# A change to a kernel

A Trainium2 kernel in Tile. Each change is traced through the code before it is run; then its result is given, and at the end why.

## The inputs

From the reference program:

~~~python
D_MODEL = 1024
BATCH = 1
SEQ = 512
DEPTH = 1
CTX_LEN = 256
GRID_W = 64
CONV_W = 1024
CONV_K = 31
LRU_W = 1024
LRU_HEADS = 16
LRU_HD = LRU_W // LRU_HEADS
LRU_CONV_K = 4
LRU_PAD = ((LRU_CONV_K - 1) // 2, LRU_CONV_K // 2)
LRU_C = 8.0
FFN_W = 2560
FFN_K = 3
N_MOD = 6
EPS = 1e-6
IN_W = 2 * CONV_W + 2 * LRU_W + 2 * D_MODEL
SPLIT_IN = (2 * CONV_W, 2 * CONV_W + LRU_W, 2 * CONV_W + 2 * LRU_W)
kernel_name = 'hybrid_conformer_rglru_prefix_dit'
_drawn_inputs = setup_inputs
def setup_inputs(seed: int = 0) -> dict:
    key = jax.random.key(seed)
    ks = jax.random.split(key, 32)
    def nrm(k, shape, scale):
        return jax.random.normal(k, shape, jnp.float32) * scale
    def gain(k, shape):
        return 1.0 + 0.05 * jax.random.normal(k, shape, jnp.float32)
    u = jax.random.uniform(ks[21], (DEPTH, 2, LRU_W), jnp.float32, minval=0.9, maxval=0.999)
    a = u ** (1.0 / LRU_C)
    lam = jnp.log(a) - jnp.log1p(-a)
    return {
        'x': nrm(ks[0], (BATCH, SEQ, D_MODEL), 1.0),
        'c': nrm(ks[1], (BATCH, D_MODEL), 1.0),
        'ctx': nrm(ks[2], (BATCH, CTX_LEN, D_MODEL), 1.0),
        'c_ctx': nrm(ks[3], (D_MODEL,), 1.0),
        'w_ada': nrm(ks[4], (DEPTH, D_MODEL, N_MOD * D_MODEL), 0.5 * D_MODEL ** -0.5),
        'b_ada': nrm(ks[5], (DEPTH, N_MOD * D_MODEL), 0.02),
        'g_pre_mix': gain(ks[6], (DEPTH, D_MODEL)),
        'g_post_mix': gain(ks[7], (DEPTH, D_MODEL)),
        'g_pre_ffn': gain(ks[8], (DEPTH, D_MODEL)),
        'g_post_ffn': gain(ks[9], (DEPTH, D_MODEL)),
        'w_in': nrm(ks[10], (DEPTH, D_MODEL, IN_W), D_MODEL ** -0.5),
        'dw_conv': nrm(ks[11], (DEPTH, CONV_K, CONV_W), CONV_K ** -0.5),
        'ln_conv_g': gain(ks[12], (DEPTH, CONV_W)),
        'ln_conv_b': nrm(ks[13], (DEPTH, CONV_W), 0.02),
        'w_proj_conv': nrm(ks[14], (DEPTH, CONV_W, D_MODEL), CONV_W ** -0.5),
        'lru_conv_w': nrm(ks[15], (DEPTH, LRU_CONV_K, LRU_W), LRU_CONV_K ** -0.5),
        'lru_conv_b': nrm(ks[16], (DEPTH, LRU_W), 0.02),
        'w_rgate': nrm(ks[17], (DEPTH, 2, LRU_HEADS, LRU_HD, LRU_HD), LRU_HD ** -0.5),
        'b_rgate': nrm(ks[18], (DEPTH, 2, LRU_W), 0.02),
        'w_igate': nrm(ks[19], (DEPTH, 2, LRU_HEADS, LRU_HD, LRU_HD), LRU_HD ** -0.5),
        'b_igate': nrm(ks[20], (DEPTH, 2, LRU_W), 0.02),
        'lru_lambda': lam,
        'w_proj_lru': nrm(ks[22], (DEPTH, LRU_W, D_MODEL), LRU_W ** -0.5),
        'w_out': nrm(ks[23], (DEPTH, D_MODEL, D_MODEL), D_MODEL ** -0.5),
        'w_up': nrm(ks[24], (DEPTH, D_MODEL, 2 * FFN_W), D_MODEL ** -0.5),
        'dw_ffn': nrm(ks[25], (DEPTH, FFN_K, FFN_K, 2 * FFN_W), 1.0 / FFN_K),
        'w_down': nrm(ks[26], (DEPTH, FFN_W, D_MODEL), FFN_W ** -0.5),
    }
def setup_inputs(seed=0):
    import zlib
    import numpy as np
    out = dict(_drawn_inputs(seed))
    spreads = {}
    factors = {'g_pre_mix': 3.248,
     'g_post_mix': 3.648,
     'g_pre_ffn': 2.975,
     'g_post_ffn': 3.782,
     'ln_conv_g': 24.687,
     'ln_conv_b': 59.267,
     'lru_conv_b': 2.753,
     'b_rgate': 26.615,
     'b_igate': 23.385}
    for name, (base, spread) in spreads.items():
        noise = np.random.default_rng([zlib.crc32(name.encode()), seed]).standard_normal(out[name].shape)
        drawn = base * np.exp(spread * noise) if base else spread * noise
        out[name] = __import__('jax').numpy.asarray(drawn.astype(out[name].dtype))
    for name, factor in factors.items():
        out[name] = (out[name] * factor).astype(out[name].dtype)
    return out
~~~

## The kernel

This version passes the check below. Parts that the changes do not touch are left out, as marked.

~~~python
from contextlib import ExitStack
import concourse.bass as bass
import concourse.tile as tile
from concourse import mybir
from concourse._compat import with_exitstack
from concourse.masks import make_identity
F32 = mybir.dt.float32
F32R = mybir.dt.float32r
AF = mybir.ActivationFunctionType
ALU = mybir.AluOpType
PSUM = bass.MemoryType.PSUM
D = 1024
NB = 8
T = 512
TC = 256
TA = T + TC
FW = 20
# ... lines 18 to 24 stand in the diff
_n = 0
for _name, _w in _COLS:
    _OFF[_name] = (_n, _w)
# ... lines 28 to 34 stand in the diff
    es.enter_context(tc.manual_schedule())
    const = es.enter_context(tc.tile_pool(name="const", bufs=1))
    ring = es.enter_context(tc.tile_pool(name="ring", bufs=1))
    tmp = es.enter_context(tc.tile_pool(name="tmp", bufs=4))
    st = es.enter_context(tc.tile_pool(name="st", bufs=4))
    pa = es.enter_context(tc.tile_pool(name="pa", bufs=1))
    pd = es.enter_context(tc.tile_pool(name="pd", bufs=1))
    es_g = ExitStack()
    pg = es_g.enter_context(tc.tile_pool(name="pg", bufs=1))
    ps_cv = es.enter_context(tc.tile_pool(name="ps_cv", bufs=2, space=PSUM))
    ps_mm = es.enter_context(tc.tile_pool(name="ps_mm", bufs=2, space=PSUM))
    P = const.tile([128, NP], F32, name="P")
    nc.sync.dma_start(out=P, in_=par)
    def col(name, i=0, n=None):
        o, w = _OFF[name]
        return P[:, o + i:o + (w if n is None else i + n)]
    idn = const.tile([128, 128], F32, name="idn")
    make_identity(nc, idn)
    ones = const.tile([128, 128], F32, name="ones")
# ... lines 54 to 58 left out
    def mm2(name):
        return ps_mm.tile([128, 1024], F32, tag="mm2", name=name)
    def mm1(name):
        return ps_mm.tile([128, 512], F32, tag="mm1", name=name)
    turn = [0]
    def mm_any(name):
        turn[0] += 1
        return mm1(name) if turn[0] % 2 else mm2(name)[:, 0:512]
    def cv_tile(name):
        return ps_cv.tile([128, 512], F32, tag="cv", name=name)
    def t_tile(name):
        return tmp.tile([128, 512], F32, tag="t", name=name)
    seq, index, raws, ready, pos = [], {}, {}, {}, {"dma": 0, "cvt": 0}
    def queue(key, src, shape, dst=None, raw=False):
        index[key] = len(seq)
        seq.append((src, shape, dst, raw))
    def dma_to(i):
        while pos["dma"] < min(len(seq), i + 1):
            n = pos["dma"]
            src, shape, _, _ = seq[n]
            if n < 5:
                raws[n] = pq.tile([128] + shape, F32, tag="wa", bufs=10, name="raw")
            else:
                raws[n] = ring.tile([128] + shape, F32, tag="raw", bufs=3, name="raw")
            nc.sync.dma_start(out=raws[n], in_=src)
            pos["dma"] += 1
    def cvt_to(i):
        while pos["cvt"] < min(len(seq), i + 1):
            n = pos["cvt"]
            dma_to(n)
            _, shape, dst, raw = seq[n]
            if raw:
                ready[n] = raws.pop(n)
            else:
                if dst is None:
                    hl = (ring.tile([128] + shape, F32R, tag="whi", bufs=4, name="whi"),
                          ring.tile([128] + shape, F32R, tag="wlo", bufs=4, name="wlo"))
                else:
                    hl = dst()
                t = raws.pop(n)
                S.activation(out=flat(hl[0]), in_=flat(t), func=AF.Copy)
                G.tensor_sub(flat(hl[1]), flat(t), flat(hl[0]))
                ready[n] = hl
            pos["cvt"] += 1
    def W(key, look=2, ahead=2):
        i = index[key]
        cvt_to(i + look)
        dma_to(i + look + ahead)
        return ready[i]
    def mm3(o, lh, ll, rh, rl, first, last):
        PE.matmul(o, lh, rh, start=first, stop=False)
        PE.matmul(o, lh, rl, start=False, stop=False)
        PE.matmul(o, ll, rh, start=False, stop=last)
    def split(src, hi, lo, eng=None):
        S.activation(out=hi, in_=src, func=AF.Copy)
        (eng or V).tensor_sub(lo, src, hi)
    def block(ps, w, rh, rl, ks=range(NB)):
        hi, lo = w
        for k in ks:
            mm3(ps, hi[:, k, :], lo[:, k, :], rh[:, k, :], rl[:, k, :], k == 0, k == NB - 1)
    def rstd_of(ss, name):
        sd = st.tile([128, 1], F32, tag="sd", name="sd" + name)
        S.activation(out=sd, in_=ss, func=AF.Sqrt, scale=1.0 / D, bias=EPS)
        r = st.tile([128, 1], F32, tag="rs", name="rs" + name)
        V.reciprocal(r, sd)
        return r
    es_r = ExitStack()
    ph = es_r.enter_context(tc.tile_pool(name="ph", bufs=1, side="right", reuse_waits="tile"))
    es_q = ExitStack()
    pq = es_q.enter_context(tc.tile_pool(name="pq", bufs=1, side="right", reuse_waits="tile"))
    xs = pg.tile([128, 4, D], F32, tag="g", name="xs")
    xnT = pd.tile([128, NB, T], F32, tag="d", name="xnT")
    Ahi = pa.tile([128, NB, T], F32R, name="Ahi")
    Alo = pa.tile([128, NB, T], F32R, name="Alo")
    chi = ph.tile([128, NB, TC], F32R, name="chi")
    clo = ph.tile([128, NB, TC], F32R, name="clo")
    xcT = pq.tile([128, NB, TC], F32, name="xcT")
# ... lines 136 to 146 stand in the diff
        if b + 1 < NB:
            queue(("g", b + 1), win[9 + b], wb)
# ... lines 149 to 166 stand in the diff
        queue(("wo", k), wout[128 * k:128 * k + 128, :], [D], lambda k=k: wo_dst(k))
    for i in range(FW):
        for s in range(2):
            queue(("up", i, s), wup[i + FW * (1 - s)], wb, (lambda s=s: up_dst(s)) if i == 2 else None)
        if i == 3 or i >= 4 and i % 2 == 0:
            j = 0 if i == 3 else (i - 2) // 2
            queue(("dn", j), wdn[0, j], [2, 512])
    queue(("dn", 9), wdn[0, 9], [2, 512])
    def norm_a(src_rows, slot, junk):
        nc.sync.dma_start(out=slot, in_=src_rows)
        ss = st.tile([128, 1], F32, tag="ss", name="ss")
        S.activation(out=junk, in_=slot, func=AF.Square, accum_out=ss)
        r = rstd_of(ss, "x")
        V.tensor_scalar(out=slot, in0=slot, scalar1=r, scalar2=None, op0=ALU.mult)
    def norm_b(slot, dst):
        for h in range(2):
            ps = cv_tile("tp_ps")
            for k in range(4):
                PE.transpose(ps[:, 128 * k:128 * k + 128], slot[:, 512 * h + 128 * k:512 * h + 128 * k + 128], idn)
            V.tensor_copy(dst[:, 4 * h:4 * h + 4, :], ps.rearrange("p (k t) -> p k t", k=4))
    sT = const.tile([128, NB, 32], F32, name="sT")
# ... lines 188 to 193 stand in the diff
        if t:
            norm_b(xs[:, t - 1, :], xnT[:, :, 128 * t - 128:128 * t])
    adl = const.tile([128, 48], F32, name="adl")
    adc = const.tile([128, 16], F32, name="adc")
    gsl = const.tile([128, 8], F32, name="gsl")
    gsc = const.tile([128, 8], F32, name="gsc")
    wq = {}
    def ada_load(q):
        for k2 in range(4):
            wq[q, k2] = pq.tile([128, 2, 512], F32, tag="wa", bufs=10, name="wa")
            nc.sync.dma_start(out=wq[q, k2], in_=wadq[q, :, 2 * k2:2 * k2 + 2, :])
    adp = {}
    def ada_mm(q):
        adp[q] = big = cv_tile("ada_ps")
        acc = big[:, 0:128]
# ... lines 209 to 214 left out
        adp[q] = big, t_tile("R")
        V.tensor_copy(adp[q][1][:, 0:128], acc)
    def ada_h(q):
        big, R = adp[q]
        tp = big[:, 128:256]
        PE.transpose(tp, R[:, 0:128], idn)
        tv = tp.rearrange("p (m j v) -> p m j v", m=2, j=2)
        for v, dst, gs in ((0, adl, gsl), (1, adc, gsc)):
            V.tensor_add(dst[:, 0:16].rearrange("p (m b) -> p m b", m=2)[:, :, 2 * q:2 * q + 2], tv[:, :, :, v],
                         col("b_ada", 0, 16).rearrange("p (m b) -> p m b", m=2)[:, :, 2 * q:2 * q + 2])
            V.scalar_tensor_tensor(out=gs[:, 2 * q:2 * q + 2], in0=dst[:, 8 + 2 * q:10 + 2 * q], scalar=1.0,
                                   in1=col("g_pre_mix", 2 * q, 2), op0=ALU.add, op1=ALU.mult)
            if v == 0:
                hs = []
                for k in (2 * q, 2 * q + 1):
                    h = t_tile("h")
                    V.tensor_scalar(out=h, in0=xnT[:, k, :], scalar1=gsl[:, k:k + 1], scalar2=adl[:, k:k + 1],
                                    op0=ALU.mult, op1=ALU.add)
# ... lines 233 to 238 stand in the diff
    n_glu = [0]
    def gate_act(ps):
        t = t_tile("tg")
        S.activation(out=t, in_=ps, func=AF.Tanh, scale=0.5)
        return t
    def gate_mul(t, ps, dst):
        V.scalar_tensor_tensor(out=dst, in0=t, scalar=1.0, in1=ps, op0=ALU.add, op1=ALU.mult)
    def glu_mul(t, ps, b):
        gate_mul(t, ps, glu[:, b, 15:15 + T])
        n_glu[0] = b + 1
    psA, psC = mm2("xr_ps"), mm2("vg_ps")
    psB = [mm1("g_ps"), mm1("v_ps")]
    first = [(("xr", 0), psA[:, 0:512]), (("g", 0), psB[0]), (("v", 0), psB[1]),
             (("g", 1), psC[:, 512:1024]), (("v", 1), psC[:, 0:512])]
    def firsts(bl, qs):
        for q in qs:
            for n in bl:
                key, ps = first[n]
                block(ps, ready[index[key]], Ahi, Alo, (2 * q, 2 * q + 1))
    ada_load(0)
    dma_to(1)
    ada_load(1)
    dma_to(4)
    ada_load(2)
    ada_load(3)
    dma_to(7)
    cvt_to(1)
    ada_mm(0)
# ... lines 267 to 298 stand in the diff
    firsts((0, 1), (1,))
    ada_mm(2)
    firsts((2,), (1,))
# ... lines 302 to 334 stand in the diff
            while n_glu[0] < b0 + 2:
                yield False
            cv = {}
            for b in (b0, b0 + 1):
                cv[b] = cv_tile("cv31")
                V.tensor_scalar(out=cv[b], in0=glu[:, b, 15:15 + T], scalar1=col("dw31", 31 * b + 15, 1), scalar2=None,
                                op0=ALU.mult)
                yield True
            for k in [i for i in range(1, 31) if i != 15] + [0]:
                for b in (b0, b0 + 1):
                    V.scalar_tensor_tensor(out=cv[b] if k else glu[:, b, 0:T], in0=glu[:, b, k:k + T],
                                           scalar=col("dw31", 31 * b + k, 1), in1=cv[b], op0=ALU.mult, op1=ALU.add)
# ... lines 347 to 358 left out
    def fill(n):
        for _ in range(n):
            if not next(filler, False):
                return
    xcs, lru = {}, {}
    def xr_post(b, ps):
        pad = xrp[b % 2]
        S.activation(out=pad[:, 1:1 + T], in_=ps[:, 0:T], func=AF.Copy)
        S.activation(out=pad[:, 515:515 + TC], in_=ps[:, T:TA], func=AF.Copy)
        lw = [col("lru_w", 4 * b + k, 1) for k in range(4)]
        xw = pl.tile([128, 770], F32, tag="xw", bufs=1, name="xw")
        S.activation(out=xw, in_=pad[:, 0:770], func=AF.Identity, scale=lw[0], bias=col("lru_b", b, 1))
# ... lines 371 to 374 left out
        V.scalar_tensor_tensor(out=xc[:, 0:T], in0=pad[:, 3:3 + T], scalar=lw[3], in1=xw[:, 0:T],
                               op0=ALU.mult, op1=ALU.add)
        V.scalar_tensor_tensor(out=xc[:, T:TA], in0=pad[:, 517:517 + TC], scalar=lw[3], in1=xw[:, 514:770],
                               op0=ALU.mult, op1=ALU.add)
        xcs[b] = xc
    def xc_split(b):
        xh = pl.tile([128, TA], F32R, tag="xh", bufs=1, name="xh")
        xl = pl.tile([128, TA], F32R, tag="xl", bufs=1, name="xl")
        split(xcs[b], xh, xl, G)
        xcs[b] = (xcs[b], xh, xl)
    def gates(b, d):
        _, xh, xl = xcs[b]
        gh, gl = ready[index["gate", b]]
        for q in range(2):
            ps = mm2("gate_ps")
            for a0, a1 in ((0, T), (T, TA)):
                mm3(ps[:, a0:a1], gh[:, 2 * d + q, :], gl[:, 2 * d + q, :], xh[:, a0:a1], xl[:, a0:a1], True, True)
            lru[b, d, q] = ps
    def gates_act(b, d):
# ... lines 394 to 400 stand in the diff
        S.activation(out=a, in_=tr, func=AF.Exp, scale=nshalf[:, i:i + 1], bias=nshalf[:, i:i + 1])
        S.activation(out=tr, in_=tr, func=AF.Tanh, scale=shalf[:, i:i + 1], bias=shalf[:, i:i + 1])
        e2 = pl.tile([128, TA], F32, tag="e2", name="e2")
        G.tensor_mul(e2, a, a)
        lru[b, d] = (a, e2)
    def gates_dve(b, d):
        tr, ti = lru[b, d, 0], lru[b, d, 1]
        a, e2 = lru[b, d]
        V.scalar_tensor_tensor(out=ti, in0=ti, scalar=1.0, in1=xcs[b][0], op0=ALU.add, op1=ALU.mult)
        fill(1)
        V.scalar_tensor_tensor(out=e2, in0=e2, scalar=1.0, in1=tr, op0=ALU.add, op1=ALU.mult)
    def scans_act(b):
        for d in range(2):
            e2 = lru[b, d][1]
            S.activation(out=e2, in_=e2, func=AF.Sqrt, scale=0.25)
    def scans(b):
        u = []
        for d in range(2):
            (V, G)[d].tensor_mul(lru[b, d, 1], lru[b, d, 1], lru[b, d][1])
            u.append(lru[b, d, 1])
        av = [lru[b, d][0] for d in range(2)]
        hf, hb = lru[b, 0, 0], lru[b, 1, 0]
        V.tensor_tensor_scan(hf[:, T:TA], av[0][:, T:TA], u[0][:, T:TA], 0.0, ALU.mult, ALU.add)
        V.tensor_tensor_scan(rec[:, b, :], av[0][:, 0:T], u[0][:, 0:T], hf[:, TA - 1:TA], ALU.mult, ALU.add)
        V.tensor_tensor_scan(hb[:, TA - 1::-1], av[1][:, TA - 1::-1], u[1][:, TA - 1::-1], 0.0, ALU.mult, ALU.add)
# ... lines 426 to 432 stand in the diff
        S.activation(out=t, in_=gts[b], func=AF.Gelu_apprx_tanh)
        gts[b] = t
    def gt_post(b):
# ... lines 436 to 442 stand in the diff
    for b in range(1, NB):
        w = W(("xr", b))
        if b == 1:
            ps = ps1
        else:
            ps = mm2("xr_ps")
            block(ps[:, 0:T], w, Ahi, Alo)
        if b >= 2:
            scans_act(b - 2)
        block(ps[:, T:TA], w, chi, clo)
        if pend is not None:
            glu_mul(*pend)
            pend = None
        if b >= 2:
# ... lines 457 to 466 stand in the diff
        else:
            gt_block(0)
        gates(b - 1, 1)
        gates_dve(b - 1, 0)
        gates_act(b - 1, 1)
        xc_split(b)
        fill(2)
        if b + 1 < NB:
            psv = mm1("v_ps")
            block(psv, W(("v", b + 1)), Ahi, Alo)
            pend = (tg, psv, b + 1)
        else:
# ... lines 479 to 499 stand in the diff
    pw1 = es_o.enter_context(tc.tile_pool(name="pw1", bufs=1, side="right", reuse_waits="tile"))
    es_s = ExitStack()
    prs = es_s.enter_context(tc.tile_pool(name="prs", bufs=1, side="right", reuse_waits="tile"))
# ... lines 503 to 511 stand in the diff
        fill(5)
    gt_act(6)
    gt_post(6)
    yb = None
    for b in range(NB):
        psg, ps = mm_any("gb_ps"), mm_any("yb_ps")
        block(psg, W(("gb", b)), Ahi, Alo)
        if b == 0:
            gt_act(NB - 1)
            gt_post(NB - 1)
            yb = pd.tile([128, NB, T], F32, tag="d", name="yb")
        fill(7)
        t = gate_act(psg)
# ... lines 525 to 580 stand in the diff
    sa = psa.tile([128, NB, T], F32, name="sa")
    sq2 = [None, None]
    def ga_block(b):
# ... lines 584 to 592 stand in the diff
        u = glu[:, b, 0:T]
        V.tensor_sub(u, u, mean)
        if b == 0:
            t = st.tile([128, T], F32, tag="lnacc", bufs=1, name="lnsq")
        else:
            t = ggb[:, 0:T] if b == 1 else t_tile("sq")
        S.activation(out=t, in_=u, func=AF.Square)
        if b < 2:
            sq2[b] = t
        elif b % 2:
# ... lines 603 to 611 stand in the diff
    rl = st.tile([128, T], F32, tag="lnacc", bufs=1, name="lnrstd")
    S.activation(out=rl, in_=var, func=AF.Sqrt, bias=EPS)
# ... lines 614 to 620 stand in the diff
        S.activation(out=u, in_=u, func=AF.Silu, scale=col("ln_g", b, 1), bias=col("ln_b", b, 1))
# ... lines 622 to 646 stand in the diff
            return (pw1.tile([128, D], F32R, tag=f"wo{k}h", name=f"wo{k}h"),
                    pw1.tile([128, D], F32R, tag=f"wo{k}l", name=f"wo{k}l"))
        if k < 5:
            return wog[:, 2 * k - 6, :], wog[:, 2 * k - 5, :]
        if k < 6:
            return (ring.tile([128, D], F32R, tag="whi", bufs=4, name="whi"),
                    ring.tile([128, D], F32R, tag="wlo", bufs=4, name="wlo"))
        return pw2.tile([128, D], F32R, name=f"wo{k}h"), pw2.tile([128, D], F32R, name=f"wo{k}l")
    def up_dst(s):
        return (wog[:, 2 * s, :].rearrange("p (a b) -> p a b", a=NB),
                wog[:, 2 * s + 1, :].rearrange("p (a b) -> p a b", a=NB))
    def ya_post(b, ps):
        t = t_tile("mm")
        V.scalar_tensor_tensor(out=t, in0=sa[:, b, :], scalar=1.0, in1=ps, op0=ALU.add, op1=ALU.mult)
        V.tensor_add(t, t, yb[:, b, :])
        split(t, Ahi[:, b, :], Alo[:, b, :])
# ... lines 663 to 677 stand in the diff
    def proj(t):
        sl = slice(128 * t, 128 * t + 128)
        ps = mm2("y_ps")
        for k in range(NB):
            wh, wl = ready[index["wo", k]]
            for n in range(2):
                ns = slice(512 * n, 512 * n + 512)
                mm3(ps[:, ns], Ahi[:, k, sl], Alo[:, k, sl], wh[:, ns], wl[:, ns], k == 0, k == NB - 1)
        return ps
    def norm2(t, ps):
        jk = px.tile([128, D], F32, tag="jk", bufs=1, name="jk")
        xw = px.tile([128, D], F32, tag="xw", name="xw2")
        ss = st.tile([128, 1], F32, tag="ss", name="ssy")
        S.activation(out=jk, in_=ps, func=AF.Square, scale=0.5, accum_out=ss)
        V.scalar_tensor_tensor(out=xw, in0=ps, scalar=0.5, in1=ggb, op0=ALU.mult, op1=ALU.mult)
        r = rstd_of(ss, "y")
        V.scalar_tensor_tensor(out=x2[:, t, :], in0=xw, scalar=r, in1=x2[:, t, :], op0=ALU.mult, op1=ALU.add)
        ss = st.tile([128, 1], F32, tag="ss", name="ssx2")
        S.activation(out=jk, in_=x2[:, t, :], func=AF.Square, accum_out=ss)
        r = rstd_of(ss, "h")
        V.tensor_scalar(out=xw, in0=x2[:, t, :], scalar1=r, scalar2=None, op0=ALU.mult)
        xns[t] = xw
    def h2(t):
        sl = slice(128 * t, 128 * t + 128)
        for h in range(2):
            hf = px.tile([128, 4, 128], F32, tag="hf", name="hf")
            tp = cv_tile("h2_ps")
            for k in range(4):
                PE.transpose(tp[:, 128 * k:128 * k + 128], xns[t][:, 512 * h + 128 * k:512 * h + 128 * k + 128], idn)
            for k in range(4):
                b = 4 * h + k
                if h:
                    S.activation(out=hf[:, k, :], in_=tp[:, 128 * k:128 * k + 128], func=AF.Identity,
                                 scale=gs2[:, b:b + 1], bias=adl[:, 24 + b:25 + b])
                else:
                    V.tensor_scalar(out=hf[:, k, :], in0=tp[:, 128 * k:128 * k + 128], scalar1=gs2[:, b:b + 1],
                                    scalar2=adl[:, 24 + b:25 + b], op0=ALU.mult, op1=ALU.add)
            hv.append((hf, 4 * h, sl))
        for hf, k, sl in hv:
# ... lines 717 to 744 stand in the diff
            ups[i, s] = mm1("up_ps") if i == 0 else ps[:, 512 * s:512 * s + 512]
            block(ups[i, s][:, 0:256], W(("up", i, s), 3 - s if i < 1 else 1), Ahi[:, :, lo_t], Alo[:, :, lo_t])
    es_2.close()
    es_o.close()
    pz = es.enter_context(tc.tile_pool(name="pz", bufs=1, side="right", reuse_waits="tile"))
    zall = pz.tile([128, 4, GH + 2, GW + 2], F32, tag="z", name="zall")
    G.memset(zall, 0.0)
    zp = [zall[:, i] for i in range(4)]
    def down(i, w, dst, tbs, first, last):
        hi, lo = w
        for t in tbs:
            sl = slice(128 * t, 128 * t + 128)
            mm3(dst[t], ach[:, i, sl], acl[:, i, sl], hi[:, i % 2, :], lo[:, i % 2, :], first, last)
# ... lines 758 to 760 left out
    def up_post(i, s, ps):
        z = zp[(2 * i + s) % 4]
        S.activation(out=z[:, 1:1 + GH, 1:1 + GW], in_=ps.rearrange("p (r c) -> p r c", c=GW), func=AF.Copy)
        c = pz.tile([128, GH, GW], F32, tag="cc", bufs=2, name="cc")
        S.activation(out=c, in_=ps.rearrange("p (r c) -> p r c", c=GW), func=AF.Copy,
                     scale=col("dw9", 9 * (i + FW * (1 - s)) + 4, 1))
        zz[i, s], cc[i, s] = z, c
    def act_silu(i):
        S.activation(out=fo[i, 0], in_=fo[i, 0], func=AF.Silu)
    def act_mul(i):
        V.tensor_mul(fo[i, 0], fo[i, 0], fo[i, 1])
        S.activation(out=ach[:, i, :], in_=fo[i, 0], func=AF.Copy)
# ... lines 773 to 775 left out
        cv = [cv_tile("cv9").rearrange("p (r c) -> p r c", c=GW) for _ in range(2)]
# ... lines 777 to 794 left out
    pact = es.enter_context(tc.tile_pool(name="pact", bufs=1, side="right", reuse_waits="tile"))
# ... lines 796 to 819 left out
    down1(FW - 2)
    down1(FW - 1)
    w2 = pz.tile([128, 4, 512], F32R, tag="z", name="w2")
    def w2_dst(j):
        if 2 <= j <= 5:
            o = 2 * (j - 2)
            return Ahi[:, o:o + 2, :], Alo[:, o:o + 2, :]
# ... lines 827 to 832 stand in the diff
    def final(t):
        ss = st.tile([128, 2], F32, tag="ss2", name="ssf")
        for n, ps in enumerate((dn[t], d2[t])):
            jk = t_tile("jk")
            S.activation(out=jk, in_=ps, func=AF.Square, accum_out=ss[:, n:n + 1])
        s1 = st.tile([128, 1], F32, tag="ss", name="ssum")
        V.tensor_add(s1, ss[:, 0:1], ss[:, 1:2])
        r = rstd_of(s1, "f")
        for n, ps in enumerate((dn[t], d2[t])):
            ns = slice(512 * n, 512 * n + 512)
            o = t_tile("o")
            V.scalar_tensor_tensor(out=o, in0=ps, scalar=r, in1=ggb2[:, ns], op0=ALU.mult, op1=ALU.mult)
# ... lines 845 to 854 stand in the diff
            down(i, ready[index["d2", j]], d2, (3,), n == 0 and i % 2 == 0, n == 9 and i % 2 == 1)
    for t in range(4):
        final(t)
def _layout(inp):
    import numpy as np
    g = {k: np.asarray(v) for k, v in inp.items()}
    def vec(a):
        return a.reshape(-1, 128).T
    def taps(a):
        k = a.shape[0]
        return a.reshape(k, -1, 128).transpose(2, 1, 0).reshape(128, -1)
# ... lines 866 to 872 stand in the diff
           "dw9": taps(g["dw_ffn"][0].reshape(9, -1))}
    par = np.concatenate([src[n] for n, _ in _COLS], axis=1)
# ... lines 875 to 882 stand in the diff
            for h in range(16):
# ... lines 884 to 890 stand in the diff
_OUTS = [((T, D), "float32")]
def kernel(**inputs):
    import numpy as _np
    import concourse.bacc as _bacc
    import concourse.tile as _tile
    from concourse import mybir as _mybir
# ... lines 897 to 899 left out
    for name, a in _layout(inputs).items():
        arrays[f"in_{name}_dram"] = a
        args.append(nc.dram_tensor(f"in_{name}_dram", a.shape, _mybir.dt.from_np(a.dtype), kind="ExternalInput").ap())
    for i, (shape, dtype) in enumerate(_OUTS):
        dt = _mybir.dt.from_np(_np.dtype(dtype))
        args.append(nc.dram_tensor(f"out_{i}_dram", shape, dt, kind="ExternalOutput").ap())
# ... lines 906 to 909 left out
~~~

## The check

Each version is built for the chip and then run in the instruction-level simulator with its race detector on. The run must end, and the outputs must be finite and agree with the reference within bounds. A version can fail by a data race, a semaphore race, a deadlock, NaN or inf, wrong values, a read of memory that it has not written, or a refusal by the build. The simulator fills memory that was never written with NaN and refuses most reads of bytes that still belong to an earlier tile. Tile gives a tile its slot at its first write; tiles of one tag take their slots in the order in which the code first writes them, while other ready work may be reordered; a deadlock over slots is found when the kernel is built.

## Change 1, to the kernel above

~~~diff
--- before.py
+++ after.py
@@ -18,7 +18,7 @@
 GW = 64
 GH = T // GW
 EPS = 1e-6
-_COLS = [("b_ada", 48), ("g_pre_mix", 8), ("g_pre_ffn", 8),
+_COLS = [("b_ada", 48), ("g_pre_mix", 8), ("g_post_mix", 8), ("g_pre_ffn", 8), ("g_post_ffn", 8),
          ("ln_g", 8), ("ln_b", 8), ("lru_b", 8), ("b_r", 16), ("b_i", 16), ("lam", 16), ("c", 8), ("c_ctx", 8),
          ("lru_w", 32), ("dw31", 248), ("dw9", 360)]
 _OFF = {}
@@ -28,7 +28,7 @@
     _n += _w
 NP = _n
 @with_exitstack
-def backbone_kernel(es: ExitStack, tc: tile.TileContext, x, ctxt, par, rows, wadq, wada, win, wgate, wpc, wpl, wout,
+def backbone_kernel(es: ExitStack, tc: tile.TileContext, x, ctxt, par, wadq, wada, win, wgate, wpc, wpl, wout,
                     wup, wdn, out):
     nc = tc.nc
     V, S, G, PE = nc.vector, nc.scalar, nc.gpsimd, nc.tensor
@@ -136,11 +136,11 @@
     w0h = ph.tile([128, NB, 128], F32R, name="w0h")
     w0l = ph.tile([128, NB, 128], F32R, name="w0l")
     wb = [NB, 128]
-    queue(("xr", 0), win[16], wb)
+    queue(("xr", 0), win[16], wb, lambda: (w0h, w0l))
     queue(("g", 0), win[8], wb)
     queue(("v", 0), win[0], wb)
     queue(("g", 1), win[9], wb)
-    queue(("v", 1), win[1], wb, lambda: (w0h, w0l))
+    queue(("v", 1), win[1], wb)
     for b in range(1, NB):
         queue(("xr", b), win[16 + b], wb)
         queue(("gate", b - 1), wgate[b - 1], [4, 128])
@@ -149,18 +149,16 @@
             queue(("v", b + 1), win[1 + b], wb)
     for b in range(NB):
         queue(("gt", b), win[24 + b], wb)
-        if b == 2:
+        if b == 1:
             queue(("gate", 7), wgate[7], [4, 128])
     for b in range(NB):
         queue(("gb", b), win[40 + b], wb)
         queue(("yb", b), wpl[b], wb)
-    ada_n = [(m, k) for m in (2, 4, 3, 5) for k in range(NB)]
     for b in range(NB):
         queue(("ga", b), win[32 + b], wb)
     for b in range(NB):
         queue(("ya", b), wpc[b], wb)
-        for m, k in ada_n[16 + b:17 + b]:
-            queue(("wa", m, k), wada[m - 2, :, k, :], [D], raw=True)
+        queue(("wa", 3, b), wada[1, :, b, :], [D], raw=True)
         if 1 < b:
             queue(("wo", b - 2), wout[128 * b - 256:128 * b - 128, :], [D], lambda b=b: wo_dst(b - 2))
     for k in (6, 7):
@@ -188,6 +186,11 @@
     G.memset(sT, 0.0)
     for v, nm in ((0, "c"), (1, "c_ctx")):
         S.activation(out=sT[:, :, v:v + 1], in_=col(nm).unsqueeze(2), func=AF.Silu)
+    xrp = []
+    for i in range(2):
+        t = ph.tile([128, 773], F32, name=f"xrp{i}")
+        G.memset(t, 0.0)
+        xrp.append(t)
     for t in range(5):
         if t < 4:
             norm_a(x[128 * t:128 * t + 128, :], xs[:, t, :], flat(Alo[:, 2 * t:2 * t + 2, :]))
@@ -233,6 +236,35 @@
                     hs.append(h)
                 for k, h in zip((2 * q, 2 * q + 1), hs):
                     split(h, Ahi[:, k, :], Alo[:, k, :])
+    def ada_step(k, w, acc):
+        s = sT[:, k, 0:1]
+        if k == 0:
+            V.tensor_scalar(out=acc, in0=w, scalar1=s, scalar2=None, op0=ALU.mult)
+        else:
+            V.scalar_tensor_tensor(out=acc, in0=w, scalar=s, in1=acc, op0=ALU.mult, op1=ALU.add)
+    def ada_cols(m, acc):
+        big = cv_tile("ada_cp")
+        for j in range(4):
+            PE.matmul(big[32 * j:32 * j + 32, 0:256], ones[:, 0:32], acc[:, 256 * j:256 * j + 256], start=True, stop=True)
+        R = t_tile("R2")
+        V.tensor_copy(R[:, 0:256], big[:, 0:256])
+        tp = big[:, 256:512]
+        for q in range(2):
+            PE.transpose(tp[:, 128 * q:128 * q + 128], R[:, 128 * q:128 * q + 128], idn)
+        V.tensor_add(adl[:, 8 * m:8 * m + 8].rearrange("p (j q) -> p j q", q=2),
+                     tp.rearrange("p (q j v) -> p j q v", q=2, j=4)[:, :, :, 0],
+                     col("b_ada", 8 * m, 8).rearrange("p (j q) -> p j q", q=2))
+    def ada_rows(m, gain, dst):
+        cl = adl[:, 8 * m:8 * m + 8]
+        V.tensor_mul(cl, cl, col(gain))
+        for n in range(2):
+            dg = t_tile("dg")
+            for j in range(4):
+                V.tensor_scalar(out=dg[:, 128 * j:128 * j + 128], in0=idn, scalar1=cl[:, 4 * n + j:4 * n + j + 1],
+                                scalar2=None, op0=ALU.mult)
+            ps = cv_tile("row_ps")
+            PE.matmul(ps, ones, dg, start=True, stop=True)
+            S.activation(out=dst[:, 512 * n:512 * n + 512], in_=ps, func=AF.Copy)
     glu = pg.tile([128, NB, T + 30], F32, tag="g", name="glu")
     G.memset(glu[:, :, 0:15], 0.0)
     G.memset(glu[:, :, T + 15:T + 30], 0.0)
@@ -267,32 +299,6 @@
     ada_h(0)
     firsts((0, 1), (0,))
     cvt_to(4)
-    sp = t_tile("sp")
-    e, w, z2, y = (sp[:, 16 * i:16 * i + 16] for i in range(4))
-    shalf = const.tile([128, 16], F32, name="shalf")
-    nshalf = const.tile([128, 16], F32, name="nshalf")
-    lam = col("lam")
-    S.activation(out=e, in_=lam, func=AF.Abs)
-    S.activation(out=e, in_=e, func=AF.Exp, scale=-1.0)
-    V.tensor_scalar(out=w, in0=e, scalar1=2.0, scalar2=None, op0=ALU.add)
-    V.reciprocal(w, w)
-    V.tensor_mul(w, w, e)
-    V.tensor_mul(z2, w, w)
-    terms = [1.0 / (2 * i + 1) for i in range(9)]
-    V.tensor_scalar(out=y, in0=z2, scalar1=terms[8], scalar2=terms[7], op0=ALU.mult, op1=ALU.add)
-    for i in range(6, -1, -1):
-        V.tensor_mul(y, y, z2)
-        V.tensor_scalar(out=y, in0=y, scalar1=terms[i], scalar2=None, op0=ALU.add)
-    V.tensor_mul(y, y, w)
-    V.tensor_scalar(out=e, in0=lam, scalar1=-1.0, scalar2=0.0, op0=ALU.mult, op1=ALU.max)
-    V.scalar_tensor_tensor(out=y, in0=y, scalar=2.0, in1=e, op0=ALU.mult, op1=ALU.add)
-    V.tensor_scalar(out=shalf, in0=y, scalar1=4.0, scalar2=None, op0=ALU.mult)
-    V.tensor_scalar(out=nshalf, in0=y, scalar1=-4.0, scalar2=None, op0=ALU.mult)
-    hbr = const.tile([128, 16], F32, name="hbr")
-    hbi = const.tile([128, 16], F32, name="hbi")
-    V.tensor_scalar(out=hbr, in0=col("b_r"), scalar1=0.5, scalar2=None, op0=ALU.mult)
-    V.tensor_scalar(out=hbi, in0=col("b_i"), scalar1=0.5, scalar2=None, op0=ALU.mult)
-    V.tensor_scalar(out=col("dw31"), in0=col("dw31"), scalar1=0.5, scalar2=None, op0=ALU.mult)
     ada_mm(1)
     ada_h(1)
     firsts((2, 3, 4), (0,))
@@ -302,33 +308,61 @@
     ada_h(2)
     firsts((3, 4), (1,))
     ada_mm(3)
-    firsts((0, 1), (2,))
-    ada_h(3)
     xc_tok = [pq.tile([128, D], F32, tag="wa", bufs=10, name="xc_tok") for _ in range(2)]
     for t in range(2):
         norm_a(ctxt[128 * t:128 * t + 128, :], xc_tok[t], flat(clo[:, 4 * t:4 * t + 4, :]))
-    firsts((2, 3, 4), (2,))
-    firsts(range(5), (3,))
-    tb, tcc = gate_act(psB[0]), gate_act(psC[:, 512:1024])
-    glu_mul(tb, psB[1], 0)
-    glu_mul(tcc, psC[:, 0:512], 1)
+    firsts((0, 1), (2,))
+    ada_h(3)
     for t in range(2):
         norm_b(xc_tok[t], xcT[:, :, 128 * t:128 * t + 128])
-    ps1 = mm2("xr_ps")
-    block(ps1[:, 0:T], W(("xr", 1), 0, 2), Ahi, Alo)
+    firsts((2, 3, 4), (2,))
     for k in range(0, NB, 2):
         h = t_tile("h").rearrange("p (a t) -> p a t", a=2)
         for a in range(2):
             V.tensor_scalar(out=h[:, a, :], in0=xcT[:, k + a, :], scalar1=gsc[:, k + a:k + a + 1],
                             scalar2=adc[:, k + a:k + a + 1], op0=ALU.mult, op1=ALU.add)
         split(h, chi[:, k:k + 2, :], clo[:, k:k + 2, :])
+    wa = [pq.tile([128, D], F32, tag="wa", bufs=10, name="wa2") for _ in range(NB)]
+    for k in range(NB):
+        nc.sync.dma_start(out=wa[k], in_=wada[0, :, k, :])
+    firsts((1, 2, 0, 3, 4), (3,))
+    cvt_to(6)
+    shalf = const.tile([128, 16], F32, name="shalf")
+    nshalf = const.tile([128, 16], F32, name="nshalf")
+    y = const.tile([128, 16], F32, name="y")
+    lam, e, w, z2 = col("lam"), P[:, _OFF["c"][0]:_OFF["c"][0] + 16], nshalf, shalf
+    S.activation(out=e, in_=lam, func=AF.Abs)
+    S.activation(out=e, in_=e, func=AF.Exp, scale=-1.0)
+    G.tensor_scalar(out=w, in0=e, scalar1=2.0, scalar2=None, op0=ALU.add)
+    V.reciprocal(w, w)
+    G.tensor_mul(w, w, e)
+    G.tensor_mul(z2, w, w)
+    terms = [1.0 / (2 * i + 1) for i in range(9)]
+    G.tensor_scalar(out=y, in0=z2, scalar1=terms[8], scalar2=terms[7], op0=ALU.mult, op1=ALU.add)
+    for i in range(6, -1, -1):
+        G.tensor_mul(y, y, z2)
+        G.tensor_scalar(out=y, in0=y, scalar1=terms[i], scalar2=None, op0=ALU.add)
+    G.tensor_mul(y, y, w)
+    G.tensor_scalar(out=e, in0=lam, scalar1=-0.5, scalar2=0.0, op0=ALU.mult, op1=ALU.max)
+    G.tensor_add(y, y, e)
+    G.tensor_scalar(out=shalf, in0=y, scalar1=8.0, scalar2=None, op0=ALU.mult)
+    G.tensor_scalar(out=nshalf, in0=y, scalar1=-8.0, scalar2=None, op0=ALU.mult)
+    hb = P[:, _OFF["b_r"][0]:_OFF["b_r"][0] + 32]
+    V.tensor_scalar(out=hb, in0=hb, scalar1=0.5, scalar2=None, op0=ALU.mult)
+    V.tensor_scalar(out=col("dw31"), in0=col("dw31"), scalar1=0.5, scalar2=None, op0=ALU.mult)
+    tb, tcc = gate_act(psB[0]), gate_act(psC[:, 512:1024])
+    block(psA[:, T:TA], ready[0], chi, clo)
+    for k in range(3):
+        ada_step(k, wa[k], wa[0])
+    glu_mul(tb, psB[1], 0)
+    glu_mul(tcc, psC[:, 0:512], 1)
+    ps1 = mm2("xr_ps")
+    block(ps1[:, 0:T], W(("xr", 1), 1, 2), Ahi, Alo)
+    for k in range(3, NB):
+        ada_step(k, wa[k], wa[0])
+    ada_cols(2, wa[0])
     es_q.close()
     pl = es_r.enter_context(tc.tile_pool(name="pl", bufs=2, side="right", reuse_waits="tile"))
-    xrp = []
-    for i in range(2):
-        t = ph.tile([128, 773], F32, name=f"xrp{i}")
-        G.memset(t, 0.0)
-        xrp.append(t)
     lacc = [None]
     def conv31():
         for b0 in range(0, NB, 2):
@@ -394,7 +428,7 @@
         i = 8 * d + b
         for q in range(2):
             t = pl.tile([128, TA], F32, tag=f"tg{q}", name=f"tg{q}")
-            S.activation(out=t, in_=lru[b, d, q][:, 0:TA], func=AF.Tanh, scale=0.5, bias=(hbr, hbi)[q][:, i:i + 1])
+            S.activation(out=t, in_=lru[b, d, q][:, 0:TA], func=AF.Tanh, scale=0.5, bias=hb[:, 16 * q + i:16 * q + i + 1])
             lru[b, d, q] = t
         tr, ti = lru[b, d, 0], lru[b, d, 1]
         a = pl.tile([128, TA], F32, tag="a", name="a")
@@ -426,7 +460,7 @@
         G.tensor_add(rec[:, b, :], rec[:, b, :], hb[:, 0:T])
     gts = {}
     def gt_block(b):
-        gts[b] = mm1("gt_ps") if b < 4 else mm_any("gt_ps")
+        gts[b] = mm2("gt_ps")[:, 0:512] if b in (4, 5) else mm1("gt_ps")
         block(gts[b], W(("gt", b)), Ahi, Alo)
     def gt_act(b):
         t = t_tile("ge")
@@ -436,7 +470,6 @@
         t = gts[b]
         V.tensor_mul(t, t, rec[:, b, :])
         split(t, rgh[:, b, :], rgl[:, b, :], G)
-    block(psA[:, T:TA], W(("xr", 0), 5, 2), chi, clo)
     xr_post(0, psA)
     xc_split(0)
     pend = None
@@ -457,10 +490,15 @@
             scans(b - 2)
         fill(4)
         W(("gate", b - 1))
+        if b == 1:
+            psg = mm1("g_ps")
+            block(psg, W(("g", 2)), Ahi, Alo)
         gates(b - 1, 0)
         xr_post(b, ps)
         gates_act(b - 1, 0)
-        if b + 1 < NB:
+        if b == 1:
+            tg = gate_act(psg)
+        elif b + 1 < NB:
             psg = mm1("g_ps")
             block(psg, W(("g", b + 1)), Ahi, Alo)
             tg = gate_act(psg)
@@ -479,21 +517,25 @@
             gt_block(1)
         gates_dve(b - 1, 1)
         fill(4)
+    W(("gate", 7), 2)
     scans_act(NB - 2)
     gt_act(0)
     gt_act(1)
+    gates(7, 0)
     scans(NB - 2)
     gt_block(2)
+    gates_act(7, 0)
     fill(2)
-    W(("gate", 7))
-    gates(7, 0)
-    gates_act(7, 0)
+    gates(7, 1)
     gt_block(3)
-    gates(7, 1)
     gates_act(7, 1)
     gates_dve(7, 0)
+    gt_act(2)
+    gt_act(3)
+    gt_block(4)
     gates_dve(7, 1)
     scans_act(7)
+    gt_block(5)
     scans(7)
     es_r.close()
     es_o = ExitStack()
@@ -503,9 +545,9 @@
     psa = es_s.enter_context(tc.tile_pool(name="psa", bufs=1, side="right", reuse_waits="tile"))
     rgh = prs.tile([128, NB, T], F32R, tag="h", name="rgh")
     rgl = prs.tile([128, NB, T], F32R, tag="l", name="rgl")
-    gt_post(0)
-    gt_post(1)
-    for b in range(4, NB):
+    for b in range(4):
+        gt_post(b)
+    for b in (6, 7):
         gt_block(b)
         gt_act(b - 2)
         gt_post(b - 2)
@@ -525,56 +567,6 @@
         block(ps, W(("yb", b)), rgh, rgl)
         gate_mul(t, ps, yb[:, b, :])
         fill(7)
-    fill(1000)
-    acc, fin = {}, {}
-    def ada_step(i, pool=None):
-        m, k = ada_n[i]
-        w = ready.pop(index["wa", m, k])
-        s = sT[:, k, 0:1]
-        for n in range(2):
-            wn = w[:, 512 * n:512 * n + 512]
-            if k == 0:
-                acc[n] = pool.tile([128, 512], F32, tag=f"acc{n}", bufs=1, name="acc") if pool else cv_tile("ada_acc")
-                V.tensor_scalar(out=acc[n], in0=wn, scalar1=s, scalar2=None, op0=ALU.mult)
-            else:
-                if k == NB - 1:
-                    fin[m, n] = t_tile("ada_fin")
-                V.scalar_tensor_tensor(out=fin[m, n] if k == NB - 1 else acc[n], in0=wn, scalar=s, in1=acc[n],
-                                       op0=ALU.mult, op1=ALU.add)
-    def ada_rows(m, dst):
-        i = 0 if m == 2 else 2
-        for n in range(2):
-            ns = slice(512 * n, 512 * n + 512)
-            ps = cv_tile("ada_row")
-            PE.matmul(ps, ones, fin[m, n], start=True, stop=True)
-            t = t_tile("ada_b")
-            nc.sync.dma_start(out=t, in_=rows[i, ns].partition_broadcast(128))
-            V.tensor_add(dst[:, ns], ps, t)
-            t = t_tile("ada_g")
-            nc.sync.dma_start(out=t, in_=rows[i + 1, ns].partition_broadcast(128))
-            V.tensor_mul(dst[:, ns], dst[:, ns], t)
-    def ada_cols(m):
-        big = cv_tile("ada_cp")
-        for j in range(4):
-            PE.matmul(big[32 * j:32 * j + 32, 0:256], ones[:, 0:32],
-                      fin[m, j // 2][:, 256 * (j % 2):256 * (j % 2) + 256], start=True, stop=True)
-        R = t_tile("R2")
-        V.tensor_copy(R[:, 0:256], big[:, 0:256])
-        tp = big[:, 256:512]
-        for q in range(2):
-            PE.transpose(tp[:, 128 * q:128 * q + 128], R[:, 128 * q:128 * q + 128], idn)
-        V.tensor_add(adl[:, 8 * m:8 * m + 8].rearrange("p (j q) -> p j q", q=2),
-                     tp.rearrange("p (q j v) -> p j q v", q=2, j=4)[:, :, :, 0],
-                     col("b_ada", 8 * m, 8).rearrange("p (j q) -> p j q", q=2))
-    def ada_dma(i):
-        m, k = ada_n[i]
-        if m == 5:
-            t = px.tile([128, D], F32, tag="wa", name="wa")
-        else:
-            t = pw1.tile([128, D], F32, tag=f"wo{i % 6 // 2}{'hl'[i % 2]}", name="wa")
-        nc.sync.dma_start(out=t, in_=wada[m - 2, :, k, :])
-        index["wa", m, k] = ("wa", i)
-        ready["wa", i] = t
     gs2 = const.tile([128, 8], F32, name="gs2")
     ggb = pw1.tile([128, D], F32, name="ggb")
     ggb2 = const.tile([128, D], F32, name="ggb2")
@@ -584,9 +576,18 @@
         ps = mm_any("ga_ps")
         block(ps, W(("ga", b)), Ahi, Alo)
         S.activation(out=sa[:, b, :], in_=ps, func=AF.Tanh, scale=0.5)
-    for i in range(6):
-        ada_dma(i)
-    ga_block(0)
+    was = {}
+    def ada_dma(k):
+        n = k if k < 6 else k - 5
+        was[k] = pw1.tile([128, D], F32, tag=f"wo{n // 2}{'hl'[n % 2]}", name="wa")
+        nc.sync.dma_start(out=was[k], in_=wada[2, :, k, :])
+    for b in range(3):
+        ga_block(b)
+        fill(7)
+    fill(1000)
+    cvt_to(index["ga", 5])
+    for k in range(6):
+        ada_dma(k)
     mean = cv_tile("mean")
     PE.matmul(mean, mones, lacc[0], start=True, stop=True)
     for b in range(NB):
@@ -603,9 +604,8 @@
             G.tensor_add(sq2[1], sq2[1], t)
         else:
             V.tensor_add(sq2[0], sq2[0], t)
-        if b == 3:
-            ga_block(1)
-    ga_block(2)
+    ga_block(3)
+    ga_block(4)
     var = cv_tile("var")
     for i in range(2):
         PE.matmul(var, mones, sq2[i], start=i == 0, stop=i == 1)
@@ -614,7 +614,7 @@
     V.reciprocal(rl, rl)
     slh = prs.tile([128, NB, T], F32R, tag="h", name="slh")
     sll = prs.tile([128, NB, T], F32R, tag="l", name="sll")
-    n_ada = 0
+    ga_block(5)
     for b in range(NB):
         u = glu[:, b, 0:T]
         V.tensor_mul(u, u, rl)
@@ -622,25 +622,15 @@
         if b:
             u = glu[:, b - 1, 0:T]
             split(u, slh[:, b - 1, :], sll[:, b - 1, :])
-        if b in (3, 7):
-            ga_block(3 + b // 4)
-            for _ in range(2):
-                ada_step(n_ada)
-                n_ada += 1
-                ada_dma(n_ada + 5)
+        if b == 3:
+            ga_block(6)
     u = glu[:, NB - 1, 0:T]
     split(u, slh[:, NB - 1, :], sll[:, NB - 1, :])
-    for b in (5, 6, 7):
-        ga_block(b)
-        for _ in range(4):
-            ada_step(n_ada)
-            n_ada += 1
-            if n_ada + 5 < 16:
-                ada_dma(n_ada + 5)
-            if n_ada == 8:
-                ada_rows(2, ggb)
-    ada_cols(4)
-    V.scalar_tensor_tensor(out=gs2, in0=adl[:, 32:40], scalar=1.0, in1=col("g_pre_ffn"), op0=ALU.add, op1=ALU.mult)
+    ga_block(7)
+    for k in range(NB):
+        ada_step(k, was[k], was[0])
+        if 0 < k < 3:
+            ada_dma(k + 5)
     wog = pg.tile([128, 4, D], F32R, tag="g", name="wog")
     def wo_dst(k):
         if k < 3:
@@ -663,15 +653,18 @@
     for b in range(NB):
         ps = mm_any("ya_ps")
         block(ps, W(("ya", b), 4 if b < 6 else 5 if b < 7 else 1, 1), slh, sll)
-        ada_step(n_ada)
-        n_ada += 1
+        if b == 0:
+            ada_cols(4, was[0])
         ya_post(b, ps)
-    ada_cols(3)
+        ada_step(b, ready.pop(index["wa", 3, b]), ggb)
+    V.scalar_tensor_tensor(out=gs2, in0=adl[:, 32:40], scalar=1.0, in1=col("g_pre_ffn"), op0=ALU.add, op1=ALU.mult)
     es_s.close()
     es_2 = ExitStack()
     pw2 = es_2.enter_context(tc.tile_pool(name="pw2", bufs=1, side="right", reuse_waits="tile"))
     px = es_2.enter_context(tc.tile_pool(name="px", bufs=2, side="right", reuse_waits="tile"))
     cvt_to(index["wo", 7])
+    ada_cols(3, ggb)
+    ada_rows(2, "g_post_mix", ggb)
     x2 = pd.tile([128, 4, D], F32, tag="d", name="x2")
     nc.sync.dma_start(out=x2, in_=x.rearrange("(t p) d -> p t d", p=128))
     xns = {}
@@ -717,28 +710,18 @@
             split(hf, Ahi[:, k:k + 4, sl], Alo[:, k:k + 4, sl])
         hv.clear()
     hv = []
-    n_ada = 24
-    ada_dma(24)
-    ada_dma(25)
     for t in range(4):
         ps = proj(t)
         if t:
             cvt_to(index["up", 0, 0] + t - 1)
             dma_to(index["up", 0, 0] + t + 2)
         norm2(t, ps)
-        for _ in range(2):
-            ada_step(n_ada, px)
-            n_ada += 1
-            if n_ada + 1 < 32:
-                ada_dma(n_ada + 1)
         if t:
             h2(t - 1)
     ups = {}
     lo_t, hi_t = slice(0, 256), slice(256, 512)
     for i in range(3):
         ps = None if i == 0 else mm2("up_ps")
-        if i == 1:
-            ada_rows(5, ggb2)
         if i == 2:
             h2(3)
         for s in range(2):
@@ -827,6 +810,8 @@
         return w2[:, 0:2, :], w2[:, 2:4, :]
     for j in range(10):
         queue(("d2", j), wdn[1, j], [2, 512], (lambda j=j: w2_dst(j)) if 2 <= j <= 6 else None)
+        if j < NB:
+            queue(("wa", 5, j), wada[3, :, j, :], [D], raw=True)
     for j in range(2):
         queue(("d2", j + 10), wdn[1, j], [2, 512])
     d2 = [mm1("d2a") for _ in range(2)] + [cv_tile("d2b") for _ in range(2)]
@@ -845,10 +830,14 @@
             V.tensor_add(o, o, x2[:, t, ns])
             nc.sync.dma_start(out=out[128 * t:128 * t + 128, ns], in_=o)
     for j in range(10):
-        w = W(("d2", j), 3)
+        w = W(("d2", j), 4)
+        if j < NB:
+            ada_step(j, ready.pop(index["wa", 5, j]), ggb2)
         for i in (2 * j, 2 * j + 1):
             down(i, w, d2, range(3), i == 0, i == FW - 1)
     cvt_to(len(seq))
+    ada_cols(5, ggb2)
+    ada_rows(5, "g_post_ffn", ggb2)
     order = list(range(2, 12))
     for n, j in enumerate(order):
         for i in (2 * j % FW, 2 * j % FW + 1):
@@ -866,7 +855,8 @@
     def blocks(w):
         n = w.shape[1] // 128
         return w.reshape(NB, 128, n, 128).transpose(2, 1, 0, 3)
-    src = {"b_ada": vec(g["b_ada"][0]), "g_pre_mix": vec(g["g_pre_mix"][0]), "g_pre_ffn": vec(g["g_pre_ffn"][0]), "ln_g": vec(g["ln_conv_g"][0]),
+    src = {"b_ada": vec(g["b_ada"][0]), "g_pre_mix": vec(g["g_pre_mix"][0]), "g_post_mix": vec(g["g_post_mix"][0]),
+           "g_pre_ffn": vec(g["g_pre_ffn"][0]), "g_post_ffn": vec(g["g_post_ffn"][0]), "ln_g": vec(g["ln_conv_g"][0]),
            "ln_b": vec(g["ln_conv_b"][0]), "lru_b": vec(g["lru_conv_b"][0]), "b_r": vec(g["b_rgate"][0].reshape(-1)),
            "b_i": vec(g["b_igate"][0].reshape(-1)), "lam": vec(g["lru_lambda"][0].reshape(-1)), "c": vec(g["c"][0]),
            "c_ctx": vec(g["c_ctx"]), "lru_w": taps(g["lru_conv_w"][0]), "dw31": taps(g["dw_conv"][0]),
@@ -875,8 +865,6 @@
     a6 = g["w_ada"][0].reshape(NB, 128, 6, 4, 2, 128)
     wadq = a6[:, :, 0:2].transpose(3, 1, 0, 2, 4, 5).reshape(4, 128, NB, 512)
     wada = g["w_ada"][0].reshape(NB, 128, 6, D).transpose(2, 1, 0, 3)[2:]
-    b6 = g["b_ada"][0].reshape(6, D)
-    rows = np.stack([b6[2], g["g_post_mix"][0], b6[5], g["g_post_ffn"][0]])
     wg = np.zeros((8, 128, 4, 128), a6.dtype)
     for q, w in enumerate((g["w_rgate"][0], g["w_igate"][0])):
         for d in range(2):
@@ -884,7 +872,7 @@
                 o = 64 * (h % 2)
                 wg[h // 2, o:o + 64, 2 * d + q, o:o + 64] = w[d, h]
     wdn = g["w_down"][0].reshape(10, 2, 128, 2, 512).transpose(3, 0, 2, 1, 4)
-    res = {"x": g["x"][0], "ctxt": g["ctx"][0], "par": par, "rows": rows, "wadq": wadq, "wada": wada,
+    res = {"x": g["x"][0], "ctxt": g["ctx"][0], "par": par, "wadq": wadq, "wada": wada,
            "win": blocks(g["w_in"][0]), "wgate": wg, "wpc": blocks(g["w_proj_conv"][0]),
            "wpl": blocks(g["w_proj_lru"][0]), "wout": g["w_out"][0], "wup": blocks(g["w_up"][0]), "wdn": wdn}
     return {k: np.ascontiguousarray(v) for k, v in res.items()}
~~~

### Trace

1. Hunks in order.
- `_COLS`: two 8-column gains added; `rows` argument dropped.
- Queue: `xr0` goes to `w0h/w0l`, `v1` to the ring; `gate7` sits after `gt1`; `wa 3 b` stays raw.
- `xrp` tiles and memsets move earlier, same pool `ph`.
- New `ada_step`, `ada_cols`, `ada_rows` (tags `cv`, `t`).
- Lambda block moves to GpSimd, with scratch inside `P`, `shalf`, `nshalf`; `hb` replaces `hbr/hbi`.
- Context norm moves earlier; eight `wa2` loads join tag `wa`; `psA` context block moves.
- `gt_block` PSUM choice; order around `gates(7, ·)`.
- `was` tiles in `wo*` tags; `ga_block` order; `ggb` and `ggb2` become accumulators.
- Tail: `wa 5 j` interleaved with `d2 j`; `ada_cols(5)` and `ada_rows(5)` before the last loop.
- Layout entries.

2. Layout. `par` concatenates `src[n] for n, _ in _COLS`, and `src` has `g_post_mix` and `g_post_ffn`. `rows` leaves both the signature and `res`. Constant space: `P` grows 64 bytes, `y` adds 64, `hbr` and `hbi` free 128.

3. Lambda arithmetic. `e` covers 16 columns from `c`, which are `c` and `c_ctx`; both were read by the Silu into `sT` earlier. `w` and `z2` alias `nshalf` and `shalf`, and both are dead when those get their final values. The old result was 2y + max(-lam,0) times 4; the new one is (y + max(-lam/2,0)) times 8, which is equal. All operands of the GpSimd instructions are SBUF. `hb` starts at `b_r` with width 32, so `16*q+i` selects `b_r`, then `b_i`. In `scans`, `hb` is local, so the closure in `gates_act` keeps the outer one.

4. Start-up slots. Tag `wa` (10 slots): 5 raws, 16 `wq`, 2 `xc_tok`, 8 `wa2`. When `wa2` is written, every `wq` reader up to `ada_mm(3)` and the raw conversions `cvt_to(4)` are already coded. `whi` holds g0, v0, g1, v1 in four slots. Does `cvt_to(6)` (xr1, gate0) starve? It needs g0 and v0 done, and `firsts((1, 2, 0, 3, 4), (3,))` finishes those two first. `block(psA[:, T:TA], ready[0], chi, clo)` reads `w0h/w0l`, written by `cvt_to(1)`; `chi` is split beforehand.

5. Adaptive sums. `ada_step(0, wa[0], wa[0])` scales in place; steps 1 to 7 add. `ada_cols` takes 256 columns per quadrant as the old one did with `fin[m, j // 2]`. `ada_rows` multiplies ones by diag(cl), which broadcasts `cl` over rows: (ada + bias) times gain, as before. `ggb` is read by `ada_cols(3, ggb)` before `ada_rows(2, ..., ggb)` overwrites it.

6. `was` tags: k=0..5 use wo0h to wo2l; k=6 maps to index 1, k=7 to index 2, issued after steps 1 and 2. `was[0]` is read last by `ada_cols(4, was[0])` at b=0. The wo0 conversion into wo0h: relative to ya0, wo0 is entry 6, and b=0 converts only to entry 4; b=1 reaches 6. That closes.

7. Raw ring in the `ya` loop, 3 slots. After `ga_block(7)` the loads are ya0, wa0, ya1, wa1. At b=0 ya1 converts, ya2 takes a freed slot and converts, and wa2 takes that slot: live wa0, wa1, wa2. `ada_step` 0 frees one before b=1 loads wo0. With slots taken from a free pool this flows, even though the step now follows `ya_post`.

8. `gt_act(0..3)` hold all four `t` slots until `gt_post`. `gates_dve(7, 1)` calls `fill(1)` in between; the rest of `conv31` is left out, so whether it takes a `t` tile there cannot be settled.

9. Tail, raw ring. Entries: d2_j at 2j and wa_j at 2j+1 for j<8, then d2_8 at 16, d2_9 at 17, d2_10 at 18, d2_11 at 19. At j=0 the d2_3 load waits for `ada_step(0)`, which needs nothing behind that load on the sync queue.

10. Tail, `whi` ring, 4 slots. `dst` is given for 2 ≤ j ≤ 6 only, so ring users are d2_0, 1, 7, 8, 9, 10, 11. The last loop reads `order = list(range(2, 12))`, so 7, 8, 9, 10 and 11 are all needed there: five tiles. d2_9 and d2_10 take the slots of d2_0 and d2_1; d2_11 must wait for d2_7's last read, in the final loop. Its conversion is coded at j=8: 16+4 clamps to 19. Before the change it waited as well, but the next ScalarE work after it was `final`, after that loop. Now `ada_rows(5, ...)` stands between.

11. Tail, `cv` slots, 2. `d2[2]` is first written in the first loop (`range(3)`) and read in `final(2)`; it keeps one slot throughout. `d2[3]` is first written in the last loop, so `ada_cp` can take the other slot, freed by VectorE reads. Then `row_ps` n=0 takes it. Its reader is `S.activation(out=dst[:, 512 * n:512 * n + 512], in_=ps, func=AF.Copy)`. `row_ps` n=1 and then `d2[3]` need that same slot.

12. Does the ScalarE copy get to run? In code order it is behind `S.activation(out=flat(hl[0]), ...)` for d2_11. That waits for TensorE's `down` on d2_7 with t=3. On TensorE this `down` is behind the matmul of `row_ps` n=1, which waits for the slot that the ScalarE copy frees. The Trainium skill's PSUM page says ScalarE's queue is strict FIFO, so a stalled conversion blocks the copy. The cycle is conversion of d2_11, d2_7 in the last loop, row matmul n=1, row copy n=0, conversion of d2_11.

13. Can anything break the cycle? The kernel enters `tc.manual_schedule()`, which points to code order per engine. Only moving the row copies ahead of the stalled conversion would free it; they carry different tags, so such a reordering is the one remaining way out.

14. Weighing: arithmetic, layout and early rings hold. The five-into-four `whi` count combined with a single free `cv` slot forms a cycle in per-engine code order, found over slots at build. The forecast is a deadlock, with doubt about whether ScalarE work may be reordered there.

Verdict before the run: it deadlocks (chance of passing: 36 in 100).

### Result

The version deadlocked.

~~~text
DeadlockException: Deadlock detected!
Tile whi_6865 (needed by I-6867, InstActivation from kernel.py::99) is waiting for a slot of tag 'whi' (without tag= or offset=, a tile's tag is its name) of pool 'ring' (bufs=4); all of that tag's slots are held by whi_6782, whi_6809, whi_6836, whi_6840.
Tile row_ps_6929 (needed by I-6930, InstMatmult from kernel.py::266) is waiting for a slot of tag 'cv' of pool 'ps_cv' (bufs=2); all of that tag's slots are held by d2b_6637, row_ps_6921.
If the tiles on a line above must be live at the same time, raise bufs= for their tag or give some of them another tag.
  line 894, in kernel: with _tile.TileContext(nc) as tc:
~~~

## Trying a fix

Steps 10 to 12 found it: whi_6865 is d2_11's high half, waiting for d2_7's slot; row_ps_6929 is the second row tile, waiting beside d2b_6637 for row_ps_6921. The row copies must be coded before j == 8 converts d2_11; all eight sums are then complete.

~~~diff
--- before.py
+++ after.py
@@ -831,4 +831,7 @@
             nc.sync.dma_start(out=out[128 * t:128 * t + 128, ns], in_=o)
     for j in range(10):
+        if j == NB:
+            ada_cols(5, ggb2)
+            ada_rows(5, "g_post_ffn", ggb2)
         w = W(("d2", j), 4)
         if j < NB:
@@ -837,6 +840,4 @@
             down(i, w, d2, range(3), i == 0, i == FW - 1)
     cvt_to(len(seq))
-    ada_cols(5, ggb2)
-    ada_rows(5, "g_post_ffn", ggb2)
     order = list(range(2, 12))
     for n, j in enumerate(order):
~~~

At j = 7 conversion reaches only entry 18, d2_10, so both row copies precede d2_11 on ScalarE. Each row tile then frees the one `cv` slot beside d2[2], and d2[3] takes it later. d2_11 may wait for d2_7, with only `final` behind it. The downs of j = 8 and 9 need conversions already coded. The remaining risk is a value fault or race elsewhere in this large change, which the failed build hid. Chance of passing: 85 in 100.

The patched version passed the check.

The pass confirms that both row copies, coded ahead of d2_11's conversion, let the build finish. The patch cures the fault and keeps the change; it was not run on a chip. "The row copies must be coded before j == 8" is too strong: shorter lookahead at j = 8 and 9, with `cvt_to(len(seq))` after `ada_rows`, would give the same order (not run). Given up: `ada_cols` and `ada_rows` now stand before the last four `down` calls of that loop.

## Why change 1 failed

The rule is that of a ring under a fixed order: an instruction that waits for a slot also holds back the later work of its engine, so nothing that leads to the freeing of that slot may stand behind it. It comes from the order that Tile keeps under `tc.manual_schedule()`, with slots given at first write. Before the change the same conversion could wait too, but on ScalarE only `final` followed it, which the last loop does not need.

On a chip. The build stops while the instructions are being ordered, so no program exists and nothing reaches a chip.

The trace in hindsight. The forecast was right. Steps 10 to 12 decided it, and they hold.

Step 13 rested on a reading of `tc.manual_schedule()`; the failing result settles that the copies were not moved ahead of the conversion. Step 12 quotes the engine's FIFO, but the deciding order is the one Tile keeps while building. Step 8 stopped at the left-out rest of `conv31`; the patched version has the same four `gt_act` calls there and passed, so that doubt is settled for the check.

To carry over. When new PSUM work is put between a prefetching conversion and the loop whose reads free that conversion's ring, and its reader runs on the conversion's engine, count the ring's live tiles at the furthest entry converted. Then ask whether that reader stands behind the stalled conversion while the engine of those reads needs its slot first.
